# A change to a kernel

A Trainium2 kernel in Tile. Each change is traced through the code before it is run; then its result is given, and at the end why.

## The inputs

From the reference program:

~~~python
D_MODEL = 1024
BATCH = 1
SEQ = 1024
DEPTH = 1
DEC_BATCH = 1
DEC_SEQ = 64
PAST_LEN = 512
CHUNK = 64
N_META = 16
HEAD_DIM = 64
D_ATT = D_MODEL // 2
D_CONV = D_MODEL - D_ATT
N_HEADS = D_ATT // HEAD_DIM
N_KV = 2
GROUP = N_HEADS // N_KV
KV_DIM = N_KV * HEAD_DIM
WINDOW = 128
BAND_CHUNKS = -(-WINDOW // CHUNK) + 1
CONV_W = 31
RMS_EPS = 1e-6
LN_EPS = 1e-5
ATTN_SCALE = HEAD_DIM ** -0.5
SPLIT_IDX = [D_ATT, D_ATT + KV_DIM, D_ATT + 2 * KV_DIM, 2 * D_ATT + 2 * KV_DIM,
             2 * D_ATT + 2 * KV_DIM + 2 * D_CONV]
D_IN = 2 * D_ATT + 2 * KV_DIM + 3 * D_CONV
kernel_name = "hymba_swa_sink_conformer_conv_stream_step"
_drawn_inputs = setup_inputs
def setup_inputs(seed: int = 0) -> dict:
    key = jax.random.key(seed)
    ks = jax.random.split(key, 18)
    rows = min(WINDOW, PAST_LEN)
    f32 = jnp.float32
    nrm = lambda k, shp: jax.random.normal(k, shp, f32)
    return {
        "x_prompt": nrm(ks[0], (BATCH, SEQ, D_MODEL)),
        "x_sample": nrm(ks[1], (DEC_BATCH, DEC_SEQ, D_MODEL)),
        "cache_k": nrm(ks[2], (DEPTH, DEC_BATCH, rows, N_KV, HEAD_DIM)),
        "cache_v": nrm(ks[3], (DEPTH, DEC_BATCH, rows, N_KV, HEAD_DIM)),
        "state_conv": 0.5 * nrm(ks[4], (DEPTH, DEC_BATCH, CONV_W - 1, D_CONV)),
        "meta_tokens": nrm(ks[5], (N_META, D_MODEL)),
        "g_pre": 1.0 + 0.05 * nrm(ks[6], (DEPTH, D_MODEL)),
        "w_in": nrm(ks[7], (DEPTH, D_MODEL, D_IN)) * D_MODEL ** -0.5,
        "sinks": 0.5 * nrm(ks[8], (DEPTH, N_HEADS)),
        "g_att": 1.0 + 0.05 * nrm(ks[9], (DEPTH, D_ATT)),
        "conv_w": nrm(ks[10], (DEPTH, CONV_W, D_CONV)) * CONV_W ** -0.5,
        "ln_g": 1.0 + 0.05 * nrm(ks[11], (DEPTH, D_CONV)),
        "ln_b": 0.02 * nrm(ks[12], (DEPTH, D_CONV)),
        "w_pw": nrm(ks[13], (DEPTH, D_CONV, D_CONV)) * D_CONV ** -0.5,
        "g_conv": 1.0 + 0.05 * nrm(ks[14], (DEPTH, D_CONV)),
        "w_out": nrm(ks[15], (DEPTH, D_ATT + D_CONV, D_MODEL)) * (D_ATT + D_CONV) ** -0.5,
        "g_post": 1.0 + 0.05 * nrm(ks[16], (DEPTH, D_MODEL)),
    }
def setup_inputs(seed=0):
    import zlib
    import numpy as np
    out = dict(_drawn_inputs(seed))
    spreads = {}
    factors = {'sinks': 8.0, 'ln_b': 5.586}
    for name, (base, spread) in spreads.items():
        noise = np.random.default_rng([zlib.crc32(name.encode()), seed]).standard_normal(out[name].shape)
        drawn = base * np.exp(spread * noise) if base else spread * noise
        out[name] = __import__('jax').numpy.asarray(drawn.astype(out[name].dtype))
    for name, factor in factors.items():
        out[name] = (out[name] * factor).astype(out[name].dtype)
    return out
~~~

## The kernel

This version passes the check below.

~~~python
from contextlib import ExitStack, contextmanager
import numpy as np
import concourse.bass as bass
import concourse.tile as tile
from concourse import mybir
from concourse.masks import make_identity
from concourse._compat import with_exitstack
F32 = mybir.dt.float32
F32R = mybir.dt.float32r
AF = mybir.ActivationFunctionType
ALU = mybir.AluOpType
P = 128
D = 1024
SEQ = 1024
DEC = 64
META = 16
NTOK = SEQ + DEC + META
NQ = SEQ + DEC
KT = D // P
HD = 64
NH = 8
W = 31
LEFT = W - 1
UW = LEFT + SEQ + LEFT + DEC
HW = UW - LEFT
SOFF = SEQ + LEFT
CH = ((0, 384), (384, 768), (768, NTOK))
LNC = ((0, 280), (280, 560), (560, 840), (840, HW))
LNR = ((0, 256), (256, 512), (512, 768), (768, HW))
NCHUNK = SEQ // HD
NKEY = 192 + META + 1
RMS_EPS = 1e-6
LN_EPS = 1e-5
QT, AT, BT, GAT, GBT = 0, 4, 8, 12, 16
KM, VM = 20, 21
PW = 22
WORDER = [AT, BT, AT + 1, BT + 1, KM, AT + 2, BT + 2, VM, AT + 3, BT + 3] + [
    QT, QT + 1, QT + 2, QT + 3, GBT, GBT + 1, GBT + 2, GAT, GBT + 3, GAT + 1, GAT + 2, GAT + 3, PW, PW + 1]
@with_exitstack
def layer_kernel(ctx: ExitStack, tc: tile.TileContext, x, x_fm, w_in, w_pw, w_out, vec, g_post,
                 bias_in, cache_kT, cache_k, cache_v, stateT,
                 y_p, y_s, nk_p, nv_p, nc_p, nk_s, nv_s, nc_s):
    nc = tc.nc
    @contextmanager
    def prio(p):
        old = tc.cur_priority
        tc.cur_priority = p
        yield
        tc.cur_priority = old
    keep = tc.keep_in_program_order
    pinned = [True]
    class Engine:
        def __init__(self, engine):
            self.engine = engine
        def __getattr__(self, name):
            op = getattr(self.engine, name)
            def call(*a, **k):
                ins = op(*a, **k)
                return keep(ins) if pinned[0] else ins
            return call
    act, dve, pool = Engine(nc.scalar), Engine(nc.vector), Engine(nc.gpsimd)
    def mm(*a, **k):
        return tc.keep_in_program_order(nc.tensor.matmul(*a, **k))
    def tp(*a, **k):
        return tc.keep_in_program_order(nc.tensor.transpose(*a, **k))
    const = ctx.enter_context(tc.tile_pool(name="const", bufs=1))
    bigp = ctx.enter_context(tc.tile_pool(name="bigp", bufs=1))
    wp = ctx.enter_context(tc.tile_pool(name="wp", bufs=2))
    m4 = ctx.enter_context(tc.tile_pool(name="m4", bufs=2))
    sm = ctx.enter_context(tc.tile_pool(name="sm", bufs=2))
    psum = ctx.enter_context(tc.tile_pool(name="psum", bufs=1, space=bass.MemoryType.PSUM))
    def ps_tile(tag, bufs, name):
        return psum.tile([P, 512], F32, tag=tag, bufs=bufs, name=name)
    def chunks(ap):
        return ap.rearrange("p (c q) -> p c q", q=HD)
    def mm_ps(name):
        return ps_tile("mm", 3, name)
    def qtile(name, shape, dt=F32):
        return sm.tile(list(shape), dt, tag="qb", bufs=1, name=name)
    def slot(tag, name, shape=(P, 1152), dt=F32):
        return m4.tile(list(shape), dt, tag=tag, bufs=4 if tag == "B" else 2, name=name)
    URG = -100000
    ident = const.tile([P, P], F32, name="ident")
    make_identity(nc, ident)
    ones_m = const.tile([P, P], F32, name="ones_m")
    dve.memset(ones_m, 1.0 / 512.0)
    mhalf = const.tile([P, 1], F32, name="mhalf")
    dve.memset(mhalf, -0.5)
    zero = const.tile([P, 1], F32, name="zero")
    dve.memset(zero, 0.0)
    warm = const.tile([P, 1], F32, name="warm")
    act.activation(warm, mhalf, AF.Sigmoid)
    vt = const.tile([P, 28 + 4 * W], F32, name="vec_t")
    bias = const.tile([P, 4, NKEY], F32, name="bias")
    kwh = [[const.tile([P, NKEY + 1], F32R, name=f"kwh{i}_{g}") for g in range(2)] for i in range(2)]
    kwl = [const.tile([P, NKEY + 1], F32R, name=f"kwl{i}") for i in range(2)]
    vB = [const.tile([P, P], F32, name=f"vB{i}") for i in range(2)]
    kTb = sm.tile([P, NTOK], F32, tag="kT", bufs=1, name="kTb")
    vTb = sm.tile([P, NTOK], F32, tag="vT", bufs=1, name="vTb")
    H = const.tile([P, 4, HW], F32, name="H")
    sqc = const.tile([P, HW], F32, name="sqc")
    ra = const.tile([P, 9], F32, name="ra")
    rc = const.tile([P, 9], F32, name="rc")
    g_pre = vt[:, 0:8]
    g_ac = vt[:, 8:16]
    ln_g = vt[:, 16:20]
    ln_b = vt[:, 20:24]
    snk = vt[:, 24:28]
    def conv_w(i, j):
        return vt[:, 28 + i * W + j:29 + i * W + j]
    raws = {}
    halves = {}
    pre = {}
    def load_raw(p, parts=((0, KT),)):
        if p < len(WORDER) and (p not in raws or parts[0][0]):
            m = WORDER[p]
            src = w_in[m] if m < PW else w_pw[m - PW]
            if not parts[0][0]:
                raws[p] = wp.tile([P, KT, P], F32, tag="wraw", bufs=2, name=f"wraw{m}") if p != 2 else None
            for a, b in parts:
                if p == 2:
                    halves[a] = sm.tile([P, 4, P], F32, tag="asq", bufs=2, name=f"wraw{m}_{a}")
                    nc.sync.dma_start(halves[a], src[:, a * P:b * P].rearrange("p (k c) -> p k c", c=P))
                    continue
                nc.sync.dma_start(raws[p][:, a:b], src[:, a * P:b * P].rearrange("p (k c) -> p k c", c=P))
    def split_w(p, on_dve=False, dst=None, a=0, b=KT):
        m = WORDER[p]
        load_raw(p)
        if not a:
            pre[m] = dst or (wp.tile([P, KT, P], F32R, tag="whi", name=f"whi{m}"),
                             wp.tile([P, KT, P], F32R, tag="wlo", name=f"wlo{m}"))
        hi, lo = pre[m]
        raw, hi, lo = halves[a] if p == 2 else raws[p][:, a:b], hi[:, a:b], lo[:, a:b]
        if on_dve:
            dve.tensor_copy(hi, raw)
        else:
            act.activation(hi, raw, AF.Copy)
        pool.tensor_tensor(out=lo, in0=raw, in1=hi.bitcast(F32), op=ALU.subtract)
    def ahead(mi, n):
        p = WORDER.index(mi)
        if n == 0:
            load_raw(p + 2)
        if n == (0 if AT <= mi < BT else 2 if BT <= mi < GAT else 1):
            split_w(p + 1)
    KG = ((0, 3), (3, 6), (6, KT))
    xT = []
    xg = {}
    rbc = {}
    hoff = ((0, 0), (1344, 1344), (0, 384))
    rx = {}
    diag = {}
    Hflat = H.rearrange("p a b -> p (a b)")
    def width(n):
        return CH[n][1] - CH[n][0]
    def load_x(n, g):
        w = width(n)
        a, b = KG[g]
        if g == 0:
            xT.append(bigp.tile([P, KT, 2, w], F32R, tag=f"big{n}", name=f"xT{n}"))
        t = slot(("T", "P", "B")[g], f"x{n}_{g}") if n < 2 else (kTb, vTb, sqc)[g]
        xg[n, g] = t[:, :(b - a) * w].rearrange("p (k t) -> p k t", t=w)
        o = KT * CH[n][0]
        keep(nc.sync.dma_start(xg[n, g], x_fm[:, o + a * w:o + b * w].rearrange("p (k t) -> p k t", t=w)))
    def split_x(n, k):
        hi_x(n, k)
        lo_x(n, k)
    def hi_x(n, k):
        src = xg[n, k // 3][:, k % 3]
        hi = xT[n][:, k, 0, :]
        act.activation(hi, src, AF.Copy, scale=g_pre[:, k:k + 1])
    def lo_x(n, k):
        src = xg[n, k // 3][:, k % 3]
        hi, lo = xT[n][:, k, 0, :], xT[n][:, k, 1, :]
        dve.scalar_tensor_tensor(out=lo, in0=src, scalar=g_pre[:, k:k + 1], in1=hi.bitcast(F32),
                                 op0=ALU.mult, op1=ALU.subtract)
    def rstd_of(dst, ss, r, n):
        dve.tensor_scalar(out=ss[:r, 0:1], in0=ss[:r, 0:1], scalar1=1.0 / n, scalar2=RMS_EPS,
                                op0=ALU.mult, op1=ALU.add)
        pool.tensor_tensor(out=dst[:r], in0=ss[:r, 0:1], in1=mhalf[:r], op=ALU.pow)
    def sq_of(n, k):
        w = width(n)
        o = hoff[n][k // 4] + k * w
        return Hflat[:, o:o + w]
    def square_x(n, g):
        w = width(n)
        a, b = KG[g]
        for k0, k1 in ((a, b),) if n < 2 or g != 1 else ((a, a + 1), (a + 1, b)):
            o = hoff[n][k0 // 4]
            act.activation(Hflat[:, o + k0 * w:o + k1 * w],
                           xg[n, g][:, k0 - a:k1 - a].rearrange("p k t -> p (k t)"), AF.Square)
    def pair_x():
        pool.tensor_tensor(out=sq_of(0, 6), in0=sq_of(0, 6), in1=sq_of(0, 7), op=ALU.add)
    def sum_x(n):
        w = width(n)
        for h in (4, 2, 1):
            o = hoff[n][h // 4] + h * w
            pool.tensor_tensor(out=Hflat[:, :h * w], in0=Hflat[:, :h * w], in1=Hflat[:, o:o + h * w], op=ALU.add)
    def renorm(g):
        a, b = KG[g]
        xf = xg[0, g]
        for k in range(a, b):
            act.activation(xf[:, k - a], xf[:, k - a], AF.Copy, scale=g_pre[:, k:k + 1])
        pool.tensor_tensor(out=xf, in0=xf, in1=rbc[0].unsqueeze(1).broadcast_to([P, b - a, 384]), op=ALU.mult)
    def resplit(g):
        a, b = KG[g]
        xf = xg[0, g]
        hi, lo = xT[0][:, a:b, 0, :], xT[0][:, a:b, 1, :]
        act.activation(hi, xf, AF.Copy)
        pool.tensor_tensor(out=lo, in0=xf, in1=hi.bitcast(F32), op=ALU.subtract)
    def add_x(n, g):
        a, b = KG[g]
        if n == 0:
            b = min(b, 7)
        for k in range(max(a, 1), b):
            dve.tensor_tensor(out=sq_of(n, 0), in0=sq_of(n, 0), in1=sq_of(n, k), op=ALU.add)
    def x_tiles(n):
        w = width(n)
        return [(j, o, min(P, w - o)) for j, o in enumerate(range(0, w, P))]
    def stat_x(n):
        ps = ps_tile("pt", 2, f"xs{n}")
        r = rx[n] = sm.tile([P, 4], F32, tag="rln", bufs=2, name=f"rx{n}")
        dve.memset(r, 1.0)
        for j, o, w in x_tiles(n):
            mm(ps[:w, 2 * j:2 * j + 2], lhsT=sq_of(n, 0)[:, o:o + w], rhs=ones_m[:, 0:2], start=True, stop=True)
        for j, o, w in x_tiles(n):
            dve.tensor_scalar(out=r[:w, j:j + 1], in0=ps[:w, 2 * j:2 * j + 1], scalar1=512.0 / D,
                              scalar2=RMS_EPS, op0=ALU.mult, op1=ALU.add)
        pool.tensor_tensor(out=r[:, :3], in0=r[:, :3], in1=mhalf.broadcast_to([P, 3]), op=ALU.pow)
    def diag_x(n):
        r = rx[n]
        diag[n] = sm.tile([P, 384], F32, tag="gate", bufs=7, name=f"xd{n}")
        for j, o, w in x_tiles(n):
            dve.tensor_scalar(out=diag[n][:, o:o + w], in0=ident[:, :w], scalar1=r[:, j:j + 1],
                              scalar2=512.0, op0=ALU.mult, op1=ALU.mult)
    def bcast_x(n):
        w = width(n)
        ps = ps_tile("pt", 2, f"xr{n}")
        mm(ps[:, :w], lhsT=ones_m, rhs=diag[n][:, :w], start=True, stop=True)
        rbc[n] = ps[:, :w]
        if n == 0:
            rbc[n] = sm.tile([P, 384], F32, tag="gate", bufs=7, name="rbc")
            act.activation(rbc[n], ps[:, :w], AF.Copy)
    def scale_x(n, g):
        a, b = KG[g]
        dve.tensor_tensor(out=xg[n, g], in0=xg[n, g],
                          in1=rbc[n].unsqueeze(1).broadcast_to([P, b - a, width(n)]), op=ALU.mult)
    KS = [(k, s) for k in range(KT) for s in range(3)]
    SK = [(k, s) for k in range(KT) for s in range(2)] + [(k, 2) for k in range(KT)]
    HK = [(k, s) for k in range(KT) for s in (0, 2, 1)]
    def unit(mi, n, done, seq=None, ps=None):
        c0, c1 = CH[n]
        if mi not in (KM, VM) and not (AT <= mi < GAT):
            c1 = min(c1, NQ)
        wd = c1 - c0
        box = []
        first = seq is not None
        seq = seq or (KS if n else SK)
        def step(k, s):
            def go():
                if not box:
                    box.append(ps_tile(ps, 2, f"g{mi}_{n}") if ps else mm_ps(f"g{mi}_{n}"))
                    if not first:
                        ahead(mi, n)
                hi, lo = pre[mi]
                lw, part = ((hi, 0), (hi, 1), (lo, 0))[s]
                mm(box[0][:, :wd], lhsT=lw[:, k, :], rhs=xT[n][:, k, part, :wd],
                   start=((k, s) == seq[0]), stop=((k, s) == seq[-1]))
                if (k, s) == seq[-1]:
                    with prio(URG):
                        done(box[0], n, c0, c1)
            return go
        return [step(k, s) for k, s in seq]
    queue = []
    taps = []
    pace = [8.6, 0]
    def tick():
        if taps:
            pace[1] += 1
            if pace[1] >= pace[0]:
                pace[1] -= pace[0]
                f, j = taps.pop(0)
                f(j)
    def fill(k):
        for _ in range(min(k, len(queue))):
            queue.pop(0)()
            tick()
    def drain():
        fill(len(queue))
    def ucols(c0, c1):
        out = []
        for a, b, off in ((0, SEQ, LEFT), (SEQ, NQ, 2 * LEFT), (NQ, NTOK, LEFT - NTOK)):
            s, e = max(c0, a), min(c1, b)
            if s < e:
                out.append((s, e, s + off))
        return out
    us = {}
    late = []
    def ab_units(i, seqs=(None,) * 3, ps=None):
        out = []
        pas = {}
        def start():
            us[i] = u = slot("B", f"u{i}")
            dve.memset(u[:, 0:LEFT - META], 0.0)
            nc.sync.dma_start(u[:, LEFT + SEQ:LEFT + SEQ + LEFT], stateT[:, i, :])
        def done_a(ps, n, c0, c1):
            if n == 0:
                start()
            pas[n] = ps
        def done_b(pb, n, c0, c1):
            if n or i > 1:
                sg = new_sg(n)
                act.activation(sg[:, :c1 - c0], pb[:, :c1 - c0], AF.Sigmoid)
                glu(sg, n, c0, c1)
                return
            box = []
            def first():
                sg = new_sg(n)
                box.append(sg)
                dve.tensor_tensor(out=sg, in0=pb[:, :384], in1=rbc[0], op=ALU.mult)
                act.activation(sg, sg, AF.Sigmoid)
            def second():
                dve.tensor_tensor(out=box[0], in0=box[0], in1=rbc[0], op=ALU.mult)
                glu(box[0], n, c0, c1)
            late.extend((first, second))
        def new_sg(n):
            return sm.tile([P, 384], F32, tag="gate", bufs=7, name=f"sg{i}_{n}")
        def glu(sg, n, c0, c1):
            u = us[i]
            for s, e, o in ucols(c0, c1):
                dve.tensor_tensor(out=u[:, o:o + e - s], in0=pas[n][:, s - c0:e - c0],
                                        in1=sg[:, s - c0:e - c0], op=ALU.mult)
            if n == 2:
                conv(i)
        for n in range(3):
            out.append((unit(AT + i, n, done_a, seqs[n], None if n else ps),
                        unit(BT + i, n, done_b, seqs[n], None if n else ps)))
        return out
    def conv_outs(i):
        u = us[i]
        ps = ps_tile("pt", 2, f"uo{i}")
        tp(ps[:LEFT, 0:P], u[:, SEQ:SEQ + LEFT], ident)
        tp(ps[:LEFT, P:2 * P], u[:, UW - LEFT:UW], ident)
        so = sm.tile([P, 2 * P], F32, tag="gate", bufs=7, name=f"uso{i}")
        act.activation(so[:LEFT], ps[:LEFT, :2 * P], AF.Copy)
        nc.sync.dma_start(nc_p[:, i * P:(i + 1) * P], so[:LEFT, 0:P])
        nc.sync.dma_start(nc_s[:, i * P:(i + 1) * P], so[:LEFT, P:2 * P])
    def conv(i):
        u = us[i]
        h = H[:, i, :]
        def tap(j):
            if j == 0:
                keep(dve.tensor_scalar(out=h, in0=u[:, 0:HW], scalar1=conv_w(i, 0), scalar2=None,
                                             op0=ALU.mult))
            else:
                keep(dve.scalar_tensor_tensor(out=h, in0=u[:, j:j + HW], scalar=conv_w(i, j), in1=h,
                                                    op0=ALU.mult, op1=ALU.add))
        taps.extend([(tap, j) for j in range(W)])
    def gtile(name):
        return sm.tile([P, 384], F32, tag="gate", bufs=7, name=name)
    rln = {}
    def ln_pre(n):
        a, b = LNR[n]
        hc = H[:, :, a:b]
        t = sqc[:, a:b]
        dve.tensor_tensor(out=t, in0=hc[:, 0], in1=hc[:, 1], op=ALU.add)
        dve.tensor_tensor(out=t, in0=t, in1=hc[:, 2], op=ALU.add)
        dve.tensor_tensor(out=t, in0=t, in1=hc[:, 3], op=ALU.add)
    def ln_mean(n):
        a, b = LNR[n]
        w = b - a
        hc = H[:, :, a:b]
        mu = mm_ps(f"mu{n}")
        mm(mu[:, :w], lhsT=ones_m, rhs=sqc[:, a:b], start=True, stop=True)
        dve.tensor_tensor(out=hc, in0=hc, in1=mu[:, :w].unsqueeze(1).broadcast_to([P, 4, w]),
                                op=ALU.subtract)
        v = sqc[:, a:b]
        act.activation(v, hc[:, 0], AF.Square)
        for i in range(1, 4):
            q = gtile(f"vq{n}_{i}")[:, :w]
            act.activation(q, hc[:, i], AF.Square)
            pool.tensor_tensor(out=v, in0=v, in1=q, op=ALU.add)
    def ln_tiles(n):
        a, b = LNR[n]
        return [(j, o, min(P, b - a - o)) for j, o in enumerate(range(0, b - a, P))]
    def ln_var(n):
        a, b = LNR[n]
        ps = mm_ps(f"var{n}")
        r = rln[n] = sm.tile([P, 4], F32, tag="rln", bufs=2, name=f"rln{n}")
        dve.memset(r, 1.0)
        for j, o, w in ln_tiles(n):
            mm(ps[:w, 2 * j:2 * j + 2], lhsT=sqc[:, a + o:a + o + w], rhs=ones_m[:, 0:2], start=True, stop=True)
        for j, o, w in ln_tiles(n):
            dve.tensor_scalar(out=r[:w, j:j + 1], in0=ps[:w, 2 * j:2 * j + 1], scalar1=LN_EPS,
                                    scalar2=None, op0=ALU.add)
        nt = len(ln_tiles(n))
        pool.tensor_tensor(out=r[:, :nt], in0=r[:, :nt], in1=mhalf.broadcast_to([P, nt]), op=ALU.pow)
    def ln_diag(n):
        a, b = LNR[n]
        d = sqc[:, a:b]
        for j, o, wt in ln_tiles(n):
            dve.tensor_scalar(out=d[:, o:o + wt], in0=ident[:, :wt], scalar1=rln[n][:, j:j + 1],
                                    scalar2=512.0, op0=ALU.mult, op1=ALU.mult)
    def ln_scale(n):
        a, b = LNR[n]
        w = b - a
        hc = H[:, :, a:b]
        ps = mm_ps(f"rstd{n}")
        mm(ps[:, :w], lhsT=ones_m, rhs=sqc[:, a:b], start=True, stop=True)
        dve.tensor_tensor(out=hc, in0=hc, in1=ps[:, :w].unsqueeze(1).broadcast_to([P, 4, w]),
                                op=ALU.mult)
    def ln_silu(n):
        a, b = LNC[n]
        w = b - a
        hc = H[:, :, a:b]
        for i in range(4):
            keep(act.activation(H[:, i, a:b], H[:, i, a:b], AF.Silu, scale=ln_g[:, i:i + 1],
                                      bias=ln_b[:, i:i + 1]))
        zh = slot("T", f"zh{n}", (P, 4, 280), F32R)
        zl = slot("P", f"zl{n}", (P, 4, 280), F32R)
        keep(act.activation(zh[:, :, :w], hc, AF.Copy))
        dve.tensor_tensor(out=zl[:, :, :w], in0=hc, in1=zh[:, :, :w].bitcast(F32),
                                op=ALU.subtract)
        return zh, zl
    def pointwise(n, wpw):
        a, b = LNC[n]
        w = b - a
        zh, zl = zs[n]
        for m in range(4):
            hi, lo = wpw[m // 2]
            off = 4 * (m % 2)
            ps = mm_ps(f"pw{n}_{m}")
            for s, (lw, z) in enumerate(((hi, zh), (lo, zh), (hi, zl))):
                for k in range(4):
                    mm(ps[:, :w], lhsT=lw[:, off + k, :], rhs=z[:, k, :w],
                       start=(k == 0 and s == 0), stop=(k == 3 and s == 2))
            with prio(URG):
                dve.tensor_tensor(out=H[:, m, a:b], in0=ps[:, :w], in1=gbs[m][:, a:b], op=ALU.mult)
                if m == 0:
                    act.activation(sqc[:, a:b], ps[:, :w], AF.Square)
                else:
                    t = sm.tile([P, 384], F32, tag="gate", bufs=7, name=f"csq{n}_{m}")
                    act.activation(t[:, :w], ps[:, :w], AF.Square)
                    pool.tensor_tensor(out=sqc[:, a:b], in0=sqc[:, a:b], in1=t[:, :w], op=ALU.add)
    def row_rstd(src, r, dst, name):
        ps = mm_ps(name)
        for o in range(0, P, r):
            mm(ps[o:o + r, 0:2], lhsT=src, rhs=ones_m[:, 0:2], start=True, stop=True)
        r = P
        t = sm.tile([P, 1], F32, tag="rr", bufs=2, name=name + "t")
        dve.tensor_scalar(out=t[:r], in0=ps[:r, 0:1], scalar1=RMS_EPS, scalar2=None,
                                op0=ALU.add)
        pool.tensor_tensor(out=dst[:r], in0=t[:r], in1=mhalf[:r], op=ALU.pow)
    asq = {}
    kb = HD + META
    att = {}
    kqs = {}
    def split_keys(i, src, a, b):
        for g in range(2):
            gs = slice(g * HD, (g + 1) * HD)
            os = slice((1 - g) * HD, (2 - g) * HD)
            act.activation(kwh[i][g][gs, a:b], src[gs], AF.Copy)
            act.activation(kwh[i][g][os, a:b], src[gs], AF.Copy)
            pool.tensor_tensor(out=kwl[i][gs, a:b], in0=src[gs], in1=kwh[i][g][gs, a:b].bitcast(F32),
                                    op=ALU.subtract)
    def att_prep(c, i):
        if c == NCHUNK:
            split_keys(i, kc, 0, P)
            split_keys(i, kTb[:, SEQ:NQ], P, 192)
        else:
            lo = max(0, P - HD * c)
            split_keys(i, kTb[:, c * HD - P + lo:c * HD + HD], lo, 192)
        qs = sm.tile([P, 2, 4, HD], F32R, tag="qs", bufs=2, name=f"qs{c}")
        for g in range(2):
            gs = slice(g * HD, (g + 1) * HD)
            os = slice((1 - g) * HD, (2 - g) * HD)
            act.activation(qs[gs, g], qb[gs, c], AF.Copy)
            pool.tensor_tensor(out=qs[os, g], in0=qb[gs, c], in1=qs[gs, g].bitcast(F32), op=ALU.subtract)
        kqs[c] = (kwh[i], kwl[i], qs)
    def att_scores(c):
        sample = c == NCHUNK
        lo = 0 if sample else max(0, P - HD * c)
        ka = P - lo
        t0 = c * HD
        kh, kl, qs = kqs.pop(c)
        sps = [ps_tile("s", 2, f"s{c}_{g}") for g in range(2)]
        for j in range(2):
            out = [sps[g][:, j * 256 + lo:j * 256 + NKEY + 1] for g in range(2)]
            qj = qs[:, :, 2 * j:2 * j + 2, :].rearrange("p g t q -> p g (t q)")
            for g in range(2):
                mm(out[g], lhsT=qj[:, g], rhs=kh[g][:, lo:], start=True, stop=False)
            for g in range(2):
                gs = slice(g * HD, (g + 1) * HD)
                mm(out[g], lhsT=qj[gs, g], rhs=kl[gs, lo:], start=False, stop=True)
        T = slot("T", f"T{c}", (P, 4, NKEY))
        st = sm.tile([P, 12], F32, tag="st", bufs=2, name=f"st{c}")
        att[c] = (sample, lo, ka, t0, T)
        for j in range(2):
            for g in range(2):
                i = 2 * g + j
                keep(dve.tensor_tensor_reduce(
                    out=T[:, i, lo:], in0=sps[g][:, j * 256 + lo:j * 256 + NKEY],
                    in1=bias[:, i, lo:], scale=-0.125, scalar=3.0e38, op0=ALU.add, op1=ALU.min,
                    accum_out=st[:, i:i + 1]))
        def exps():
            for i in (0, 2, 1, 3):
                act.activation(T[:, i, lo:], T[:, i, lo:], AF.Exp, scale=-1.0,
                               bias=st[:, i:i + 1], accum_out=st[:, 4 + i:5 + i])
        def norm():
            keep(dve.reciprocal(st[:, 8:12], st[:, 4:8]))
            for i in range(4):
                keep(dve.tensor_scalar(out=T[:, i, lo:], in0=T[:, i, lo:],
                                             scalar1=st[:, 8 + i:9 + i], scalar2=None, op0=ALU.mult))
        return exps, norm
    def att_transpose(c):
        sample, lo, ka, t0, T = att[c]
        pt = slot("P", f"PT{c}", (P, 2, 512))
        if ka:
            pa = ps_tile("pt", 2, f"pa{c}")
            for i in range(4):
                tp(pa[:ka, i * P:(i + 1) * P], T[:, i, lo:P], ident)
            act.activation(pt[:ka, 0, :], pa[:ka, :], AF.Copy)
        pb = ps_tile("pt", 2, f"pb{c}")
        for i in range(4):
            tp(pb[:kb, i * P:(i + 1) * P], T[:, i, P:P + kb], ident)
        keep(dve.tensor_copy(pt[:kb, 1, :], pb[:kb, :]))
        vps = ps_tile("av", 1, f"vps{c}")
        vb = vB[c % 2]
        va = None
        if sample:
            va = vcache
        elif ka:
            tp(vps[:ka, P:2 * P], vTb[:, t0 - P + lo:t0], ident)
            va = sm.tile([P, P], F32, tag="va", bufs=2, name=f"va{c}")
        tp(vps[:HD, 0:P], vTb[:, t0:t0 + HD], ident)
        act.activation(vb[:HD], vps[:HD, 0:P], AF.Copy)
        if ka and not sample:
            act.activation(va[:ka], vps[:ka, P:2 * P], AF.Copy)
        att[c] += (pt, va, vb)
    def att_values(c):
        sample, lo, ka, t0, T, pt, va, vb = att[c]
        av = ps_tile("av", 1, f"av{c}")
        for part in range(2):
            for g in range(2):
                if part == 0 and ka:
                    mm(av[g * HD:(g + 1) * HD, :256], lhsT=va[:ka, g * HD:(g + 1) * HD],
                       rhs=pt[:ka, 0, g * 256:(g + 1) * 256], start=True, stop=False)
                if part == 1:
                    mm(av[g * HD:(g + 1) * HD, :256], lhsT=vb[:kb, g * HD:(g + 1) * HD],
                       rhs=pt[:kb, 1, g * 256:(g + 1) * 256], start=(ka == 0), stop=True)
        av4 = av[:, :256].rearrange("p (t q) -> p t q", t=4)
        act.activation(qb[:, c], av4, AF.Copy)
        Tt = c // 2
        if Tt not in asq:
            asq[Tt] = sm.tile([P, 4, P], F32, tag="asq", bufs=2, name=f"asq{Tt}")
        o = (c % 2) * HD
        act.activation(asq[Tt][:, :, o:o + HD], qb[:, c], AF.Square)
        if c % 2 or sample:
            w = HD if sample else P
            s = asq[Tt]
            pool.tensor_tensor(out=s[:, 0:2, :w], in0=s[:, 0:2, :w], in1=s[:, 2:4, :w], op=ALU.add)
            pool.tensor_tensor(out=s[:, 0, :w], in0=s[:, 0, :w], in1=s[:, 1, :w], op=ALU.add)
    def att_stats(Tt):
        w = HD if Tt == 8 else P
        row_rstd(asq[Tt][:, 0, :w], w, ra[:, Tt:Tt + 1], f"ra{Tt}")
    warm_ps = ps_tile("av", 1, "warm_ps")
    for _ in range(14):
        mm(warm_ps[:, :P], lhsT=ident, rhs=ident, start=True, stop=True)
    keep(nc.sync.dma_start(vt, vec))
    h1, h2 = (0, 4), (4, KT)
    load_x(0, 0)
    load_raw(0, [h1])
    load_raw(1, [h1])
    load_x(0, 1)
    load_raw(0, [h2])
    load_raw(1, [h2])
    load_x(0, 2)
    wq = qtile("wq", (P, 4, KT, P), F32R)
    split_x(0, 0)
    split_w(0, b=4)
    split_x(0, 1)
    split_w(1, True, b=4)
    split_x(0, 2)
    (a0, b0), (a1, b1) = ([list(u) for u in zip(*ab_units(i, (SK, KS, KS) if i else (SK, HK, HK), (None, "s")[i]))]
                          for i in range(2))
    def run(*units, at={}):
        for i, fs in enumerate(zip(*units)):
            for f in at.get(i, ()):
                f()
            for f in fs:
                f()
                tick()
    def call(f, *a, **k):
        return lambda: f(*a, **k)
    def by(u, m):
        return [lambda fs=u[i:i + m]: [f() for f in fs] for i in range(0, len(u), m)]
    S, N, L, H_, L_ = split_x, scale_x, call, hi_x, lo_x
    run(by(a0[0][:2 * KT], 2), by(b0[0][:2 * KT], 2), at={
        0: [L(square_x, 0, 0)],
        1: [L(add_x, 0, 0), L(S, 0, 3), L(S, 0, 4)],
        2: [L(split_w, 0, a=4), L(S, 0, 5), L(split_w, 1, True, a=4)],
        4: [L(S, 0, 6), L(S, 0, 7), L(square_x, 0, 1)],
        5: [L(square_x, 0, 2), L(load_raw, 2, [h1, h2]), L(load_x, 1, 0),
            L(load_x, 1, 1), L(load_x, 1, 2), L(load_raw, 3, [h1, h2]), L(add_x, 0, 1)],
        6: [L(pair_x)],
        7: [L(split_w, 2, dst=(wq[:, 0], wq[:, 1]), b=4), L(add_x, 0, 2)]})
    run(a0[0][2 * KT:])
    for g in range(3):
        load_x(2, g)
    run(b0[0][2 * KT:], at={
        3: [L(stat_x, 0)], 4: [L(split_w, 2, a=4), L(square_x, 1, 0), L(add_x, 1, 0)], 6: [L(square_x, 1, 1)]})
    run(a1[0], at={
        2: [L(square_x, 1, 2), L(diag_x, 0)],
        3: [L(add_x, 1, 1)],
        8: [L(bcast_x, 0), L(add_x, 1, 2), L(split_w, 3, dst=(wq[:, 2], wq[:, 3]), b=4)] + [L(square_x, 2, g) for g in range(3)],
        21: [L(stat_x, 1), late.pop(0), L(split_w, 3, a=4)],
        22: [L(diag_x, 1), late.pop(0)]})
    load_raw(4)
    load_raw(5)
    run(b1[0], at={
        0: [L(sum_x, 2)],
        8: [L(bcast_x, 1), L(N, 1, 0), L(H_, 1, 0), L(H_, 1, 1), L(N, 1, 1), L(L_, 1, 0), L(L_, 1, 1)],
        16: [L(S, 1, 2)]})
    run(by(a0[1], 3), by(b0[1], 3), at={
        0: [L(S, 1, 3), L(H_, 1, 4), L(H_, 1, 5), L(N, 1, 2), L(L_, 1, 4), L(L_, 1, 5)],
        1: [L(H_, 1, 6), L(H_, 1, 7)], 3: [L(stat_x, 2), L(L_, 1, 6), L(L_, 1, 7)], 4: [L(diag_x, 2)],
        5: [L(bcast_x, 2), L(N, 2, 0), L(S, 2, 0), L(S, 2, 1), L(N, 2, 1)]})
    run(by(a0[2], 3), by(b0[2], 3), at={
        0: [L(S, 2, 2), L(S, 2, 3)], 1: [L(S, 2, 4), L(S, 2, 5), L(renorm, 0)],
        2: [L(N, 2, 2), L(S, 2, 6), L(S, 2, 7)], 5: late, 7: [L(resplit, 0), L(renorm, 1)]})
    run(a1[1], at={4: [L(split_w, 4)], 12: [L(resplit, 1), L(renorm, 2)]})
    run(b1[1])
    run(a1[2], at={8: [L(resplit, 2)]})
    run(b1[2])
    qb = qtile("qb", (P, NCHUNK + 1, 4, HD))
    keep(nc.sync.dma_start(bias, bias_in))
    for t in range(4):
        dve.tensor_scalar(out=bias[:, t, NKEY - 1:NKEY], in0=snk[:, t:t + 1], scalar1=8.0,
                                scalar2=None, op0=ALU.mult)
    kc = sm.tile([P, P], F32, tag="asq", bufs=2, name="kc")
    keep(nc.sync.dma_start(kc, cache_kT))
    vcache = sm.tile([P, P], F32, tag="va", bufs=2, name="vcache")
    keep(nc.sync.dma_start(vcache, cache_v))
    keep(nc.sync.dma_start(nk_s[0:64], cache_k[64:128]))
    keep(nc.sync.dma_start(nv_s[0:64], cache_v[64:128]))
    def add_ab(i):
        pace[0] = 8.9
        for ua, ub in ab_units(i):
            queue.extend(ua + ub)
    def add_kv(mi, dst):
        pace[0] = 8.4
        for n in range(3):
            queue.extend(unit(mi, n, lambda ps, n, c0, c1: act.activation(
                dst[:, c0:c1], ps[:, :c1 - c0], AF.Copy)))
    def add_q(t):
        for n in range(3):
            queue.extend(unit(QT + t, n, lambda ps, n, c0, c1: act.activation(
                qb[:, c0 // HD:c1 // HD, t, :], chunks(ps[:, :c1 - c0]), AF.Copy)))
    gbs = {}
    def add_gb(t):
        def done(ps, n, c0, c1):
            if n == 0:
                gbs[t] = slot("B", f"gb{t}")
                pool.memset(gbs[t][:, SEQ:SOFF], 0.0)
            for s, e, o in ((c0, min(c1, SEQ), c0), (max(c0, SEQ), c1, SOFF)):
                if s < e:
                    act.activation(gbs[t][:, o:o + e - s], ps[:, s - c0:e - c0], AF.Copy)
        for n in range(3):
            queue.extend(unit(GBT + t, n, done))
    gas = []
    def gate_att(ready):
        for g in [g for g in gas if all(c in ready for c in range(g[2] // HD, g[3] // HD))]:
            gas.remove(g)
            t, n, c0, c1, gt = g
            keep(act.activation(gt[:, :c1 - c0], gt[:, :c1 - c0], AF.Silu))
            dst = qb[:, c0 // HD:c1 // HD, t, :]
            pool.tensor_tensor(out=dst, in0=dst, in1=chunks(gt[:, :c1 - c0]), op=ALU.mult)
    def add_ga(t):
        def done(ps, n, c0, c1):
            gt = sm.tile([P, 384], F32, tag="gate", bufs=7, name=f"ga{t}_{n}")
            act.activation(gt[:, :c1 - c0], ps[:, :c1 - c0], AF.Copy)
            gas.append((t, n, c0, c1, gt))
        for n in range(3):
            queue.extend(unit(GAT + t, n, done))
    add_kv(KM, kTb)
    fill(24)
    conv_outs(0)
    fill(36)
    conv_outs(1)
    drain()
    add_ab(2)
    drain()
    add_kv(VM, vTb)
    fill(60)
    conv_outs(2)
    drain()
    add_ab(3)
    fill(24)
    for i in range(2):
        split_keys(i, kTb[:, NQ:NTOK], 192, 208)
        for t in kwh[i] + [kwl[i]]:
            pool.tensor_copy(t[:, 208:], zero.broadcast_to([P, 2]))
    mps = ps_tile("pt", 2, "mps")
    tp(mps[:META, :P], vTb[:, NQ:NTOK], ident)
    for i in range(2):
        act.activation(vB[i][64:64 + META], mps[:META, :P], AF.Copy)
    ops_ = ps_tile("pt", 2, "ops")
    tp(ops_[:, 0:P], kTb[:, SEQ - P:SEQ], ident)
    tp(ops_[:, P:2 * P], vTb[:, SEQ - P:SEQ], ident)
    tp(ops_[:HD, 2 * P:3 * P], kTb[:, SEQ:NQ], ident)
    tp(ops_[:HD, 3 * P:4 * P], vTb[:, SEQ:NQ], ident)
    so = slot("P", "kvo", (P, 512))
    act.activation(so[:, 0:256], ops_[:, 0:256], AF.Copy)
    act.activation(so[:HD, 256:512], ops_[:HD, 256:512], AF.Copy)
    nc.sync.dma_start(nk_p, so[:, 0:P])
    nc.sync.dma_start(nv_p, so[:, P:2 * P])
    nc.sync.dma_start(nk_s[64:128], so[:HD, 2 * P:3 * P])
    nc.sync.dma_start(nv_s[64:128], so[:HD, 3 * P:4 * P])
    drain()
    pace[0] = 8.4
    for t in range(4):
        add_q(t)
    fill(60)
    conv_outs(3)
    drain()
    for add, t in ((add_gb, 0), (add_gb, 1), (add_gb, 2), (add_ga, 0), (add_gb, 3), (add_ga, 1),
                   (add_ga, 2), (add_ga, 3)):
        add(t)
    order = [NCHUNK] + list(range(NCHUNK))
    fill(72)
    pace[0] = 14
    fill(8)
    att_prep(order[0], 0)
    fill(16)
    L0, GATE, REST = 9, (13, 15), 60
    for i in range(max(len(order) + 1, L0 + 9)):
        left = len(order) + 1 - i
        quota = (max(24, -(-(len(queue) - REST) // left)) if i else 40) if left > 0 else 26
        n = i - L0
        if i == 2:
            pace[0] = 10
        if i < len(order):
            exps, norm = att_scores(order[i])
        if i + 1 < len(order):
            att_prep(order[i + 1], (i + 1) % 2)
        fill((32 if i == 1 else 4) if left > 0 else 0)
        if 0 < i <= len(order):
            att_transpose(order[i - 1])
        if i < len(order):
            exps()
        if i in GATE:
            gate_att(order[:i - 1])
        fill(8 if left > 0 else 4)
        if n == 0:
            while taps:
                f, j = taps.pop(0)
                f(j)
        for step, d in ((ln_pre, 0), (ln_diag, 2)):
            if n - d in (0, 2, 4, 6):
                step((n - d) // 2)
        if i < len(order):
            norm()
        fill(8 if left > 0 else 4)
        if 0 < i <= len(order):
            att_values(order[i - 1])
        if 3 <= i < len(order) + 3:
            c = order[i - 3]
            if c % 2 or c == NCHUNK:
                att_stats(c // 2)
        for step, d in ((ln_mean, 0), (ln_var, 1), (ln_scale, 2)):
            if n - d in (0, 2, 4, 6):
                fill(2)
                step((n - d) // 2)
        fill((quota - 20 if left > 0 else 8) - (2 if 0 <= n <= 8 else 0))
    pinned[0] = False
    zs = {n: ln_silu(n) for n in range(2)}
    for i in range(4):
        keep(act.activation(gbs[i][:, :HW], gbs[i][:, :HW], AF.Silu))
    pinned[0] = True
    split_w(len(WORDER) - 1, dst=[sm.tile([P, KT, P], F32R, tag=t, bufs=1, name=f"w1{t}")
                                  for t in ("kT", "vT")])
    pinned[0] = False
    gate_att(order)
    drain()
    gate_att(order)
    for n in range(4):
        if 0 < n < 3:
            zs[n + 1] = ln_silu(n + 1)
        pointwise(n, [pre[PW], pre[PW + 1]])
    att_stats(7)
    DVEHI = (0,1,2, 3)
    wo = {}
    order = [4, 5, 6, 7, 0, 1, 2, 3]
    for pz in range(3):
        ks = order[3 * pz:3 * pz + 3]
        bt = bigp.tile([P, len(ks), 2, D], F32R, tag=f"big{pz}", name=f"wo{pz}")
        for i, k in enumerate(ks):
            raw = wp.tile([P, KT * P], F32, tag="wraw", bufs=2, name=f"woraw{k}")
            nc.sync.dma_start(raw, w_out[k])
            hi = bt[:, i, 0, :]
            lo = bt[:, i, 1, :]
            if k in DVEHI:
                dve.tensor_scalar(out=hi, in0=raw, scalar1=g_ac[:, k:k + 1], scalar2=None, op0=ALU.mult)
            else:
                act.activation(hi, raw, AF.Copy, scale=g_ac[:, k:k + 1])
            dve.scalar_tensor_tensor(out=lo, in0=raw, scalar=g_ac[:, k:k + 1],
                                           in1=hi.bitcast(F32), op0=ALU.mult, op1=ALU.subtract)
            wo[k] = (hi, lo)
    gp = slot("B", "gpost", (P, D))
    nc.sync.dma_start(gp, g_post.broadcast_to([P, D]))
    def merged(T):
        r = P if T < 8 else HD
        h0 = T * P if T < 8 else SOFF
        mh = wp.tile([P, KT, P], F32R, tag="whi", name=f"mh{T}")
        ml = wp.tile([P, KT, P], F32R, tag="wlo", name=f"ml{T}") if T < 8 else mh[:, :, r:]
        for half in range(2):
            d = mh[:, 4 * half:4 * half + 4, :r]
            dl = ml[:, 4 * half:4 * half + 4, :r]
            if half:
                src = H[:, :, h0:h0 + r]
            else:
                src = qb[:, 2 * T:2 * T + r // HD].rearrange("p c t q -> p t c q")
                d = d.rearrange("p t (c q) -> p t c q", q=HD)
                dl = dl.rearrange("p t (c q) -> p t c q", q=HD)
            act.activation(d, src, AF.Copy)
            dve.tensor_tensor(out=dl, in0=src, in1=d.bitcast(F32), op=ALU.subtract)
        return mh, ml
    def parts(T, mh, ml, half):
        steps = ((P, ml, 0), (P, mh, 1), (P, mh, 0)) if T < 8 else ((HD, mh, 1), (P, mh, 0))
        out = [(k, m, lw, wo[k][i]) for k in range(4 * half, 4 * half + 4) for m, lw, i in steps]
        out.insert(0, out.pop(len(steps) - 1))
        return [u + (i == 0, i == len(out) - 1) for i, u in enumerate(out)]
    def rc_rstd(T):
        r = P if T < 8 else HD
        h0 = T * P if T < 8 else SOFF
        row_rstd(sqc[:, h0:h0 + r], r, rc[:, T:T + 1], f"rc{T}")
    for T in (0, 1, 8, 2, 3, 4, 5, 6, 7):
        t0 = T * P
        r = P if T < 8 else HD
        mh, ml = merged(T)
        xi = slot("T", f"xr{T}", (P, D))
        nc.sync.dma_start(xi[:r], x[t0:t0 + r])
        y = slot("B", f"y{T}", (P, D))
        junk = sm.tile([P, 512], F32, tag="asq", bufs=2, name=f"yj{T}")
        ss = sm.tile([P, 6], F32, tag="yss", bufs=3, name=f"yss{T}")
        cuts = [0, 512, 1024] if T < 7 or T == 8 else [0, 512, 768, 1024]
        for j, (j0, j1) in enumerate(zip(cuts, cuts[1:])):
            js = slice(j0, j1)
            for half in (1, 0):
                ps = mm_ps(f"y{T}_{j}_{half}")[:, :j1 - j0]
                for k, m, lw, rh, st, sp in parts(T, mh, ml, half):
                    mm(ps[:m], lhsT=lw[:, k, :m], rhs=rh[:, js], start=st, stop=sp)
                if T == 0 and j < 2 and half == 1:
                    rc_rstd(8 * j)
                if j == 1 and half == 0 and T < 7:
                    rc_rstd(T + 1)
                with prio(URG):
                    if half == 1:
                        act.activation(y[:, js], ps, AF.Copy, scale=rc[:, T:T + 1])
                    else:
                        dve.scalar_tensor_tensor(out=y[:, js], in0=ps, scalar=ra[:, T:T + 1],
                                                       in1=y[:, js], op0=ALU.mult, op1=ALU.add)
            if T == 8:
                act.activation(junk[:r], y[r:P, js], AF.Copy)
                dve.tensor_tensor(out=y[:r, js], in0=y[:r, js], in1=junk[:r], op=ALU.add)
            act.activation(junk[:r, :j1 - j0], y[:r, js], AF.Square, accum_out=ss[:r, j:j + 1])
            if j:
                dve.tensor_tensor(out=ss[:r, 0:1], in0=ss[:r, 0:1], in1=ss[:r, j:j + 1], op=ALU.add)
            if j1 == D:
                rstd_of(ss[:, 5:6], ss, r, D)
            dve.tensor_tensor(out=y[:r, js], in0=y[:r, js], in1=gp[:r, js], op=ALU.mult)
        o = slot("P", f"o{T}", (P, D))
        dst = y_p[t0:t0 + r] if T < 8 else y_s
        for j in range(1 if T < 7 else 2):
            js = slice(0, D) if T < 7 else slice(512 * j, 512 * j + 512)
            dve.scalar_tensor_tensor(out=o[:r, js], in0=y[:r, js], scalar=ss[:r, 5:6], in1=xi[:r, js],
                                           op0=ALU.mult, op1=ALU.add)
            nc.sync.dma_start(dst[:, js], o[:r, js])
_OUTS = [(1024, 1024), (64, 1024), (128, 128), (128, 128), (30, 512),
         (128, 128), (128, 128), (30, 512)]
_SHAPES = [(1, 1024, 1024), (1, 64, 1024), (1, 1, 128, 2, 64), (1, 1, 128, 2, 64),
           (1, 1, 30, 512), (1, 1, 128, 2, 64), (1, 1, 128, 2, 64), (1, 1, 30, 512)]
def _head_cols(base):
    return [np.r_[base + 64 * t:base + 64 * t + 64, base + 64 * (t + 4):base + 64 * (t + 4) + 64]
            for t in range(4)]
def _plain_cols(base, n):
    return [np.arange(base + 128 * i, base + 128 * (i + 1)) for i in range(n)]
def _layout(inputs):
    f = {k: np.asarray(v) for k, v in inputs.items()}
    x = np.concatenate([f["x_prompt"][0], f["x_sample"][0], f["meta_tokens"]], axis=0)
    w = f["w_in"][0].reshape(8, 128, -1)
    cols = (_head_cols(0) + _plain_cols(1280, 4) + _plain_cols(1792, 4) + _head_cols(768)
            + _plain_cols(2304, 4) + _plain_cols(512, 2))
    w_in = np.stack([w[:, :, c].transpose(1, 0, 2).reshape(128, 1024) for c in cols])
    hrow = np.concatenate(_head_cols(0))
    orow = np.concatenate([hrow, np.arange(512, 1024)])
    w_out = f["w_out"][0][orow].reshape(8, 128, 1024)
    pw = f["w_pw"][0].reshape(4, 128, 2, 2, 128)
    w_pw = pw.transpose(2, 1, 3, 0, 4).reshape(2, 128, 1024)
    fm = lambda a: a.reshape(-1, 128).T
    sinks = f["sinks"][0].reshape(4, 2)
    vec = np.concatenate([
        fm(f["g_pre"][0]), fm(f["g_att"][0][hrow]), fm(f["g_conv"][0]), fm(f["ln_g"][0]),
        fm(f["ln_b"][0]), np.repeat(sinks.T, 64, axis=0),
        f["conv_w"][0].reshape(31, 4, 128).transpose(2, 1, 0).reshape(128, 124)], axis=1)
    bias = np.zeros((2, 64, 4, NKEY), np.float32)
    dist = np.abs(np.arange(64)[:, None] + 128 - np.arange(192)[None, :]).astype(np.float32)
    for i in range(4):
        for h2 in range(2):
            bias[h2, :, i, :192] = -8.0 * 2.0 ** -(2 * i + h2 + 1) * dist
    st = f["state_conv"][0, 0].reshape(30, 4, 128).transpose(2, 1, 0)
    ck = f["cache_k"][0, 0].reshape(128, 128)
    cv = f["cache_v"][0, 0].reshape(128, 128)
    xk = x.T.reshape(KT, P, NTOK).transpose(1, 0, 2)
    x_fm = np.concatenate([xk[:, :, a:b].reshape(P, -1) for a, b in CH], axis=1)
    return [x, x_fm, w_in, w_pw, w_out, vec, f["g_post"].reshape(1, 1024),
            bias.reshape(128, 4, NKEY), ck.T, ck, cv, st]
_IN_NAMES = ["x", "x_fm", "w_in", "w_pw", "w_out", "vec", "g_post", "bias", "cache_kT", "cache_k",
             "cache_v", "stateT"]
def kernel(**inputs):
    import concourse.bacc as _bacc
    from concourse.bass_utils import run_bass_kernel_spmd as _run
    nc = _bacc.Bacc("TRN2", target_bir_lowering=False, num_devices=1)
    arrays, args = {}, []
    for name, a in zip(_IN_NAMES, _layout(inputs)):
        a = np.ascontiguousarray(a)
        arrays[f"in_{name}_dram"] = a
        args.append(nc.dram_tensor(f"in_{name}_dram", a.shape, mybir.dt.from_np(a.dtype),
                                   kind="ExternalInput").ap())
    for i, shape in enumerate(_OUTS):
        args.append(nc.dram_tensor(f"out_{i}_dram", shape, F32, kind="ExternalOutput").ap())
    with tile.TileContext(nc) as tc:
        layer_kernel(tc, *args)
    r = _run(nc, [arrays], core_ids=[0])
    return tuple(np.asarray(r.results[0][f"out_{i}_dram"]).reshape(s) for i, s in enumerate(_SHAPES))
~~~

## The check

Each version is built for the chip and then run in the instruction-level simulator with its race detector on. The run must end, and the outputs must be finite and agree with the reference within bounds. A version can fail by a data race, a semaphore race, a deadlock, NaN or inf, wrong values, a read of memory that it has not written, or a refusal by the build. The simulator fills memory that was never written with NaN and refuses most reads of bytes that still belong to an earlier tile. Tile gives a tile its slot at its first write; tiles of one tag take their slots in the order in which the code first writes them, while other ready work may be reordered; a deadlock over slots is found when the kernel is built.

## Change 1, to the kernel above

~~~diff
--- before.py
+++ after.py
@@ -643,11 +643,11 @@
     keep(nc.sync.dma_start(nk_s[0:64], cache_k[64:128]))
     keep(nc.sync.dma_start(nv_s[0:64], cache_v[64:128]))
     def add_ab(i):
-        pace[0] = 8.9
+        pace[0] = 8.7
         for ua, ub in ab_units(i):
             queue.extend(ua + ub)
     def add_kv(mi, dst):
-        pace[0] = 8.4
+        pace[0] = 8.2
         for n in range(3):
             queue.extend(unit(mi, n, lambda ps, n, c0, c1: act.activation(
                 dst[:, c0:c1], ps[:, :c1 - c0], AF.Copy)))
@@ -716,7 +716,7 @@
     nc.sync.dma_start(nk_s[64:128], so[:HD, 2 * P:3 * P])
     nc.sync.dma_start(nv_s[64:128], so[:HD, 3 * P:4 * P])
     drain()
-    pace[0] = 8.4
+    pace[0] = 8.2
     for t in range(4):
         add_q(t)
     fill(60)
@@ -726,7 +726,7 @@
                    (add_ga, 2), (add_ga, 3)):
         add(t)
     order = [NCHUNK] + list(range(NCHUNK))
-    fill(72)
+    fill(0)
     pace[0] = 14
     fill(8)
     att_prep(order[0], 0)
@@ -775,10 +775,8 @@
     zs = {n: ln_silu(n) for n in range(2)}
     for i in range(4):
         keep(act.activation(gbs[i][:, :HW], gbs[i][:, :HW], AF.Silu))
-    pinned[0] = True
-    split_w(len(WORDER) - 1, dst=[sm.tile([P, KT, P], F32R, tag=t, bufs=1, name=f"w1{t}")
+    split_w(len(WORDER) - 1, on_dve=True, dst=[sm.tile([P, KT, P], F32R, tag=t, bufs=1, name=f"w1{t}")
                                   for t in ("kT", "vT")])
-    pinned[0] = False
     gate_att(order)
     drain()
     gate_att(order)
~~~

### Trace

1. Hunks, in order.
 - `add_ab`: pace 8.9 to 8.7. `add_kv`: 8.4 to 8.2. `pace[0]` before `add_q`: 8.4 to 8.2. These move conv taps (DVE; `u` tiles of tag B, `H`).
 - `fill(72)` becomes `fill(0)`: 72 queued matmul steps move into the attention loop (tags B, gate, wraw, mm).
 - Last `split_w`: hi moves from ACT to DVE, and its instructions are no longer pinned (tags kT, vT, wraw).

2. Taps. Each `conv(i)` appends 31, so 124 in all. From the tick that closes b0[2] there are 97 ticks at 8.6: 11 taps, rest 2.4. KM: 74.4/8.2 gives 9 (20). ab2: 144.6/8.7 gives 16 (36). VM: 9 (45). ab3: 16 (61, rest 8.4). Q: 296.4/8.2 gives 36 (97). The list never runs dry, and each `conv(i)` is called after the last `glu` of its `u`.

3. Can a gb tile wait for a `u` whose taps come later in DVE order? Tag B has 4 slots, first written as x0_2, x1_2, u0, u1, u2, u3, gb0 to gb3. So u2 and u3 take the x slots, and gb0 to gb3 follow u0 to u3. First gb writes fall at queue steps 24, 96, 168 and 312 (order gb0, gb1, gb2, ga0, gb3). With 97 taps issued before the queue starts, u0 (31), u1 (62) and u2 (93) are finished in program order. Only gb3 needs all 124.

4. gb3, by hand. Before the loop, 8+16=24 steps are taken; 552 remain.
 - i=0 takes 40 (64). i=1: quota ceil(452/17)=27, plus 28, reaches 119.
 - i=2: ceil(397/16)=25 (144); 25 per trip brings i=8 to 294.
 - i=9: `fill(4)` and `fill(8)` reach 306, then `while taps:` flushes, then `fill(8)` crosses 312.
 All of u3's taps therefore precede gb3's first write. `conv_outs(3)` is earlier still. The slot wait points backwards.

5. Gate tiles, 7 slots. ga completions are at 240, 264, 288, 384, 408, 432, 456, 480, 504, 528, 552, 576. Trips 9 to 12 end at 319, 344, 371, 396 (an even n of 2, 4 or 6 adds 2).
 - i=13: at 400, four ga tiles are held; chunks 0..10 and 16 are ready, so ga0_0 and ga1_0 go. Then ga1_1 makes three, plus three transient `vq`.
 - i=15: at 450, ga0_1 and ga1_1 go; two are held. ga2_0 joins, plus three `vq`: six.
 - i=17 ends at 520 with five held: ga0_2, ga1_2, ga2_0..2.
 `gate_att(order)` frees all five before `drain()` writes ga3's three. Its silus depend on nothing in ga3. No slot cycle.

6. The queue now holds 56 steps when the last `split_w` runs. Is `raws[23]` there? ga3 is position 21; its first step, 505, calls `load_raw(p + 2)`, so the DMA is issued before 520; `load_raw(p)` inside `split_w` would also cover it. `split_w(22)` comes at step 529, in the drain, hence after split 23. Does that inversion hurt? Split 23 has its own destinations in kT and vT; split 22 takes whi and wlo, whose previous holders end with ga2 at 504. raw22 and raw23 fill the two wraw slots; neither split waits for the other, and `woraw4` is first written after both in code. `pointwise` reads `pre[PW]` after the drain, so the name exists.

7. The DVE form: `dve.tensor_copy(hi, raw)`, fp32 SBUF into a F32R SBUF tile, the branch already used with `split_w(1, True)`. The Trainium skill lists VectorE as reading and writing SBUF. The pool subtraction reads hi, so the remainder follows whichever engine rounded. Unpinned, can the copy overwrite kTb while attention reads it? The new kT tile takes its slot only after every reader of kTb; the last are scores preparation in the loop. vTb likewise ends with `att_transpose`. The Trainium skill warns that a same-engine read-after-write is not safe by order alone; the dependencies here are tracked by tile, pinned or not.

8. Earlier taps and early H scratch: tap 0 of `conv(i)` overwrites `H[:, i]`, used before for squares. The scratch readers are issued during the x phase, and conv(0) begins after the last of them. Pace does not reach back there. PSUM tags keep their sizes and the PE order stays pinned; `att_prep(order[0], 0)` reads qb after the Q drain.

9. Weighing. Arithmetic is unchanged; only order moves. The riskiest new access is gb3's first write into u3's slot, six steps after the tap flush, closed by `while taps:` at n == 0. The split inversion closes on separate destinations. No fault was met; the remaining risk is a scheduler cycle among the unpinned end-phase instructions. The forecast is a pass.

Verdict before the run: it passes the check (chance of passing: 87 in 100).

### Result

The version passed the check.

## Why change 1 passed

A near version deadlocked:

~~~text
DeadlockException: Deadlock detected!
Tile wraw15_2762 (needed by I-2763, InstDMACopy from kernel.py::125) is waiting for a slot of tag 'wraw' of pool 'wp' (bufs=2); all of that tag's slots are held by wraw13_2181, wraw14_2476.
Tile gb3_2544 (needed by I-2545, InstMemset from kernel.py::58) is waiting for a slot of tag 'B' of pool 'm4' (bufs=4); all of that tag's slots are held by gb0_1712, gb1_1824, gb2_1979, u3_1113.
If the tiles on a line above must be live at the same time, raise bufs= for their tag or give some of them another tag.
  line 931, in kernel: with tile.TileContext(nc) as tc:
~~~

From that version to this one:

~~~diff
--- before.py
+++ after.py
@@ -644,9 +644,9 @@
     keep(nc.sync.dma_start(nv_s[0:64], cache_v[64:128]))
     def add_ab(i):
-        pace[0] = 8.9
+        pace[0] = 8.7
         for ua, ub in ab_units(i):
             queue.extend(ua + ub)
     def add_kv(mi, dst):
-        pace[0] = 8.4
+        pace[0] = 8.2
         for n in range(3):
             queue.extend(unit(mi, n, lambda ps, n, c0, c1: act.activation(
@@ -717,5 +717,5 @@
     nc.sync.dma_start(nv_s[64:128], so[:HD, 3 * P:4 * P])
     drain()
-    pace[0] = 8.4
+    pace[0] = 8.2
     for t in range(4):
         add_q(t)
@@ -727,10 +727,10 @@
         add(t)
     order = [NCHUNK] + list(range(NCHUNK))
-    fill(72)
+    fill(0)
     pace[0] = 14
     fill(8)
     att_prep(order[0], 0)
     fill(16)
-    L0, GATE, REST = 10, (13, 15), 60
+    L0, GATE, REST = 9, (13, 15), 60
     for i in range(max(len(order) + 1, L0 + 9)):
         left = len(order) + 1 - i
@@ -738,5 +738,5 @@
         n = i - L0
         if i == 2:
-            pace[0] = 12
+            pace[0] = 10
         if i < len(order):
             exps, norm = att_scores(order[i])
@@ -776,8 +776,6 @@
     for i in range(4):
         keep(act.activation(gbs[i][:, :HW], gbs[i][:, :HW], AF.Silu))
-    pinned[0] = True
-    split_w(len(WORDER) - 1, dst=[sm.tile([P, KT, P], F32R, tag=t, bufs=1, name=f"w1{t}")
+    split_w(len(WORDER) - 1, on_dve=True, dst=[sm.tile([P, KT, P], F32R, tag=t, bufs=1, name=f"w1{t}")
                                   for t in ("kT", "vT")])
-    pinned[0] = False
     gate_att(order)
     drain()
~~~

The place that could most easily have broken is `gb3`, the last of the four `gb` tiles of tag B: its first write needs `u3`'s slot, so none of the 124 taps may stand in the pinned DVE order behind work that waits for that write; it is enough that all are issued before it. By count this holds. 97 taps are issued before the queue, 8 more by step 119 at pace 14, and at `pace[0] = 10` the last falls at step 301. `gb3`'s write comes at step 312. `while taps:` at i=9, step 306, finds an empty list and is a backstop.

The near version has `fill(72)`, pace 12, `L0` 10 and slower early paces. There 95 taps precede the queue, 103 are out at step 72, 111 at step 188 and 122 when i=7 reaches step 312. Two taps remain; at pace 12 they come only at steps 323 and 335, behind that write, and the flush at i=10 is later still. The message shows it: `gb3_2544` waits while `u3_1113` holds a slot. Likely the pinned ACT copy into `gb3` then blocks `exps()`, the DVE work behind it and so the taps; `wraw15_2762` is probably the same stall, since `wraw13`'s split is behind it.

The rule, from the message and the stated slot behaviour: a tile's first write may not wait on work ordered behind it.

The trace in hindsight. The forecast was right. Step 4 decided it: the loop counts 64, 119, 144, 294 and 306 recount correctly, as do step 2's 11, 20, 36, 45, 61 and 97 and step 5's gate counts.

Step 9 is false in "closed by `while taps:` at n == 0": the 124th tap is issued at step 301, so the list is empty at 306 and the paces close the slot wait. Step 4's "then `while taps:` flushes" has the same slip, though its conclusion that all of `u3`'s taps precede the write stands. In the passing kernel before the change the write came in i=7, before the flush, and `pace[0] = 10` protected it: the last tap fell at step 309.

The pass settles step 9's doubt about a scheduler cycle among the unpinned end-phase instructions, for the build. Step 7's ordering on a chip is not settled by the simulator.

To carry over. When a change moves queue steps or tap pacing in a kernel with pinned engine order, count how many releasing instructions of the old tile (here `u3`'s taps) are issued before the first write of the tile that takes its slot; a later flush does not help if it stands behind work that waits for that write.
